# A change to a kernel

A Trainium2 kernel in Tile. Each change is traced through the code before it is run; then its result is given, and at the end why.

## The inputs

From the reference program:

~~~python
D_MODEL = 1024
BATCH = 1
SEQ = 2048
DEPTH = 1
D_INNER = D_MODEL
M_WIDTH = D_INNER // 2
M_HEADS = 4
M_HEAD_DIM = M_WIDTH // M_HEADS
H_WIDTH = D_INNER - M_WIDTH
H_GROUPS = 8
HYENA_ORDER = 2
N_DIR = 2
CHUNK = 128
FILTER_EMB = 33
FILTER_HIDDEN = 64
N_SIN = 3
DECAY_TARGET = 1e-2
FAST_DECAY_PCT = 0.3
SLOW_DECAY_PCT = 1.5
D_FF = 4 * D_MODEL
N_GATE = 2 * N_DIR * M_HEADS
EPS = 1e-6
OFF_MQ = 0
OFF_MK = OFF_MQ + M_WIDTH
OFF_HV = OFF_MK + M_WIDTH
OFF_HX1 = OFF_HV + H_WIDTH
OFF_HX2 = OFF_HX1 + H_WIDTH
N_CONV = OFF_HX2 + H_WIDTH
OFF_MV = N_CONV
OFF_MO = OFF_MV + M_WIDTH
OFF_GATE = OFF_MO + M_WIDTH
N_IN = OFF_GATE + N_GATE
kernel_name = "hybrid_mlstm_hyena_sandwich_block"
_drawn_inputs = setup_inputs
def setup_inputs(seed: int = 0) -> dict:
    key = jax.random.key(seed)
    ks = jax.random.split(key, 32)
    f32 = jnp.float32
    nrm = lambda k, shape, scale: jax.random.normal(k, shape, f32) * scale
    gain = lambda k, n: 1.0 + 0.05 * jax.random.normal(k, (n,), f32)
    i_bias = nrm(ks[6], (M_HEADS,), 0.1)
    f_bias = jnp.linspace(3.0, 6.0, M_HEADS, dtype=f32) + nrm(ks[7], (M_HEADS,), 0.1)
    i_bias_b = nrm(ks[8], (M_HEADS,), 0.1)
    f_bias_b = jnp.linspace(3.0, 6.0, M_HEADS, dtype=f32) + nrm(ks[9], (M_HEADS,), 0.1)
    return {
        "x": jax.random.normal(ks[0], (BATCH, SEQ, D_MODEL), f32),
        "norm_mix_pre": gain(ks[1], D_MODEL),
        "norm_mix_post": gain(ks[2], D_MODEL),
        "norm_mlp_pre": gain(ks[3], D_MODEL),
        "norm_mlp_post": gain(ks[4], D_MODEL),
        "w_in": nrm(ks[5], (D_MODEL, N_IN), D_MODEL ** -0.5),
        "b_gates": jnp.concatenate([i_bias, f_bias, i_bias_b, f_bias_b]),
        "conv_w": nrm(ks[10], (3, N_CONV), 3 ** -0.5),
        "conv_b": nrm(ks[11], (N_CONV,), 0.02),
        "mlstm_norm_w": gain(ks[12], M_WIDTH),
        "hyena_norm_w": gain(ks[13], H_WIDTH),
        "filt_w1": nrm(ks[14], (FILTER_EMB, FILTER_HIDDEN), FILTER_EMB ** -0.5),
        "filt_b1": nrm(ks[15], (FILTER_HIDDEN,), 0.02),
        "filt_w2": nrm(ks[16], (FILTER_HIDDEN, FILTER_HIDDEN), FILTER_HIDDEN ** -0.5),
        "filt_b2": nrm(ks[17], (FILTER_HIDDEN,), 0.02),
        "filt_w3": nrm(ks[18], (FILTER_HIDDEN, FILTER_HIDDEN), FILTER_HIDDEN ** -0.5),
        "filt_b3": nrm(ks[19], (FILTER_HIDDEN,), 0.02),
        "filt_w4": nrm(ks[20], (FILTER_HIDDEN, N_DIR * HYENA_ORDER * H_WIDTH), FILTER_HIDDEN ** -0.5),
        "filt_freq": 1.0 + 0.05 * jax.random.normal(ks[21], (N_SIN, FILTER_HIDDEN), f32),
        "filt_bias": nrm(ks[22], (HYENA_ORDER, H_WIDTH), 0.1),
        "w_out": nrm(ks[23], (D_INNER, D_MODEL), D_INNER ** -0.5),
        "w_mlp_in": nrm(ks[24], (D_MODEL, D_FF), D_MODEL ** -0.5),
        "w_mlp_out": nrm(ks[25], (D_FF, D_MODEL), D_FF ** -0.5),
    }
def setup_inputs(seed=0):
    import zlib
    import numpy as np
    out = dict(_drawn_inputs(seed))
    spreads = {}
    factors = {'filt_bias': 3.608}
    for name, (base, spread) in spreads.items():
        noise = np.random.default_rng([zlib.crc32(name.encode()), seed]).standard_normal(out[name].shape)
        drawn = base * np.exp(spread * noise) if base else spread * noise
        out[name] = __import__('jax').numpy.asarray(drawn.astype(out[name].dtype))
    for name, factor in factors.items():
        out[name] = (out[name] * factor).astype(out[name].dtype)
    return out
~~~

## The kernel

This version passes the check below. Parts that the changes do not touch are left out, as marked.

~~~python
import math
from contextlib import ExitStack
import numpy as np
import concourse.bass as bass
from concourse import mybir
F32 = mybir.dt.float32
F32R = mybir.dt.float32r
AF = mybir.ActivationFunctionType
ALU = mybir.AluOpType
AX = mybir.AxisListType
PSUM = bass.MemoryType.PSUM
DRAM = bass.MemoryType.DRAM
S = 2048
D = 1024
DFF = 4096
# ... lines 16 to 26 stand in the diff
    u = np.ascontiguousarray(x, dtype=np.float32).view(np.uint32).astype(np.uint64)
    u = (u + 0x7FF + ((u >> 12) & 1)) & 0xFFFFF000
    return u.astype(np.uint32).view(np.float32)
def _parts(x):
# ... lines 31 to 34 left out
def host_constants():
    f32 = np.float32
    tp = 2.0 * np.pi
    out = {}
    def half_dft(na):
        a = np.arange(na)[:, None]
        j = np.arange(32)[None]
        re = np.cos(tp * ((a * j) % 64) / 64)
        im = -np.sin(tp * ((a * j) % 64) / 64)
# ... lines 44 to 46 left out
    s1 = np.zeros((128, 2, 128))
    s1i = np.zeros((128, 2, 128))
# ... lines 49 to 52 left out
    for b in range(4):
        q = slice(b * 32, b * 32 + 32)
        s1[q, 0, q] = re
        s1[q, 1, q] = im
        s1i[q, 0, q] = wre.T / 4096
        s1i[q, 1, q] = wim.T / 4096
# ... lines 59 to 117 left out
    hi, lo = math.log(1e-2) / 0.3, math.log(1e-2) / 1.5
# ... lines 119 to 122 left out
    pa, pb = p % 64, p // 64
    out["c_t"] = np.ascontiguousarray(-np.stack([tn[64 * pa + 2 * g + pb] for g in range(32)], axis=1))
    return out
class Builder:
    def __init__(self, nc, tc, io, out):
        self.nc, self.tc, self.io, self.out = nc, tc, io, out
        self.pe, self.dve, self.act, self.pool = nc.tensor, nc.vector, nc.scalar, nc.gpsimd
    def mm3(self, ps, w, x, first, last):
        pe = self.pe
        if not isinstance(x, tuple):
            pe.matmul(ps, w, x, start=first, stop=last)
            return
        pe.matmul(ps, w[1], x[0], start=first, stop=False)
        pe.matmul(ps, w[0], x[1], start=False, stop=False)
        pe.matmul(ps, w[0], x[0], start=False, stop=last)
    def split(self, hi, lo, src, eng_lo=None, eng_hi=None):
        eng_hi = eng_hi or self.act
        if eng_hi is self.act:
            self.act.copy(hi, src)
        else:
            eng_hi.tensor_copy(hi, src)
        (eng_lo or self.dve).tensor_tensor(lo, src, hi.bitcast(F32), ALU.subtract)
    def operand(self, wk, src, name, bufs, eng_lo=None, eng_hi=None):
        if name not in SPLIT:
            return src
        hi = wk.tile(list(src.shape), F32R, tag="hi" + name, name="hi", bufs=bufs)
        lo = wk.tile(list(src.shape), F32R, tag="lo" + name, name="lo", bufs=bufs)
        self.split(hi, lo, src, eng_lo, eng_hi)
        return hi, lo
    def stage_const(self, wk, name, src, shape, bufs):
        parts = name in SPLIT
        t = wk.tile(shape + [256 if parts else 128], F32R if parts else F32, tag="c" + name, name="c" + name, bufs=bufs)
        if parts:
            self.pool.dma_start(t, src)
        else:
            self.load(t, src)
        return t
    @staticmethod
    def pick(name, c):
        return (c[:, 0:128], c[:, 128:256]) if name in SPLIT else c
    @staticmethod
    def skew(n, lag, early, late, cost=1.0):
        held = {}
        for i in range(n + lag):
            if i < n:
                held[i] = early(i)
            if i >= lag:
                late(i - lag, held.pop(i - lag))
            yield cost
    @staticmethod
    def weave(*parts):
        live = [[g, n, 0.0] for g, n in parts]
        while live:
            p = min(live, key=lambda q: q[2] / q[1])
            try:
                p[2] += next(p[0])
            except StopIteration:
                live.remove(p)
    def load(self, out, in_):
        self.nc.sync.dma_start(out, in_)
    def store(self, out, in_):
        self.nc.scalar.dma_start(out, in_)
    def rstd(self, pool, ss, n, w, tag):
        sd = pool.tile([128, w], F32, tag=tag + "_sd", name=tag + "_sd")
        self.act.activation(sd, ss, AF.Sqrt, scale=1.0 / n, bias=self.eps)
        r = pool.tile([128, w], F32, tag=tag + "_r", name=tag + "_r")
        self.dve.reciprocal(r, sd)
        return r
    def build(self):
        tc, nc = self.tc, self.nc
        with ExitStack() as c:
            cp = c.enter_context(tc.tile_pool(name="cp", bufs=1))
            dr = c.enter_context(tc.tile_pool(name="dr", bufs=1, space=DRAM))
# ... lines 196 to 205 left out
            self.ks = [dt([32, 64, 2, 512], f"ks{o}") for o in range(2)]
            self.kn = [dt([1, 512], f"kn{o}") for o in range(2)]
            self.vp = [dt([16, 128, 512], f"vp{i}") for i in range(3)]
            self.qk = [dt([4, 128, S], f"qk{i}") for i in range(2)]
# ... lines 210 to 217 stand in the diff
            with ExitStack() as c2:
                self.weave((self.filters(c2), 100), (self.normalise(c2), 40))
            with ExitStack() as c2:
                self.weave((self.project_hyena(c2), 260), (self.spectra(c2), 50))
            with ExitStack() as c2:
# ... lines 223 to 230 stand in the diff
        hs.close()
        yield from self.gates()
        with ExitStack() as c:
            yield from self.mlstm(c)
    def filters(self, c):
        tc, nc, io = self.tc, self.nc, self.io
        pe, dve, act, pool = self.pe, self.dve, self.act, self.pool
        if True:
            kp = c.enter_context(tc.tile_pool(name="kp", bufs=1, side="right"))
            wk = c.enter_context(tc.tile_pool(name="kwk", bufs=2, side="right"))
            ps = c.enter_context(tc.tile_pool(name="kps", bufs=6, space=PSUM))
            w1 = kp.tile([66, 128], F32, name="w1")
            w23 = kp.tile([128, 2, 128], F32, name="w23")
            pool.memset(w1, 0.0)
            pool.memset(w23, 0.0)
            bf = kp.tile([128, 6], F32, name="bf")
            for i in range(2):
                o = 64 * i
                self.load(w1[33 * i:33 * i + 33, o:o + 64], io["filt_w1"])
                self.load(w23[o:o + 64, 0, o:o + 64], io["filt_w2"])
                self.load(w23[o:o + 64, 1, o:o + 64], io["filt_w3"])
# ... lines 252 to 257 stand in the diff
                for q in range(4):
                    cs = slice(q * 512, q * 512 + 512)
                    rows = 66 if n == 0 else 128
                    if n == 0:
                        self.load(hid[0:66, cs], io["c_z"][:, cs])
                    pt = ps.tile([128, 512], F32, tag="k", name="pt")
                    pe.matmul(pt, w, hid[0:rows, cs], start=True, stop=True)
# ... lines 265 to 276 stand in the diff
            self.load(w4f[0:64], io["filt_w4"][:, 0:1024])
            self.load(w4f[64:128], io["filt_w4"][:, 1024:2048])
            w4 = self.operand(kp, w4f, "w4", 1)
            delta = kp.tile([128, 512], F32, name="delta")
            self.load(delta, io["c_delta"][0].partition_broadcast(128))
            tcol = kp.tile([128, 32], F32, name="tcol")
            self.load(tcol, io["c_t"])
            s1k = self.pick("s1k", self.stage_const(kp, "s1k", io["c_s1k"], [128], 1))
            hv = hid.rearrange("p (a b) -> p b a", b=64)
# ... lines 286 to 292 left out
            def filt(i):
                g, o = divmod(i, 2)
                lg = lt[g % NB]
                if o == 0:
                    for e in range(2):
                        rows = slice(64 * e, 64 * e + 64)
                        src = hv[rows, 2 * g:2 * g + 2, :]
                        hi = lg[0][rows, :, 32 * e:32 * e + 32]
                        dve.tensor_copy(hi, src)
                        if parts:
                            dve.tensor_tensor(lg[1][rows, :, 32 * e:32 * e + 32], src, hi.bitcast(F32), ALU.subtract)
                    ew[g] = wk.tile([128, 512], F32, tag="ew", name="ew")
                    act.activation(ew[g], delta, AF.Exp, scale=tcol[:, g:g + 1])
                lw = tuple(e.rearrange("p b a -> p (b a)") for e in lg)
                pt = ps.tile([128, 512], F32, tag="k", name="pt")
                cs = slice(512 * o, 512 * o + 512)
                if parts:
                    self.mm3(pt, lw, (w4[0][:, cs], w4[1][:, cs]), True, True)
                else:
                    self.mm3(pt, lw[0], w4[:, cs], True, True)
                kt = wk.tile([128, 512], F32, tag="kt", name="kt", bufs=3)
                dve.tensor_tensor(kt, pt, ew[g], ALU.mult)
                if g == 0:
                    fb = wk.tile([1, 512], F32, tag="ew", name="fb")
                    self.load(fb, io["filt_bias"][o:o + 1, :])
                    dve.tensor_tensor(kt[0:1], kt[0:1], fb, ALU.add)
                return self.operand(wk, kt, "s1k", 3, eng_lo=pool)
            def spread(i, x):
                g, o = divmod(i, 2)
                p2 = ps.tile([128, 512], F32, tag="k", name="p2")
                self.mm3(p2, s1k, x, True, True)
                if o == 0:
                    ew["st"] = wk.tile([128, 2, 512], F32, tag="kst", name="kst", bufs=2)
                st = ew["st"]
                act.copy(st[:, o], p2)
                if o == 1:
                    for q in range(4):
                        self.store(self.dk[:, 32 * q + g, :, :], st[32 * q:32 * q + 32])
            ew = {}
            yield from self.skew(64, 2, filt, spread, 1.4)
    def spectra(self, c):
        tc, io = self.tc, self.io
        dve, act, pool = self.dve, self.act, self.pool
        wk = c.enter_context(tc.tile_pool(name="k2", bufs=2, side="right"))
        ps = c.enter_context(tc.tile_pool(name="k2ps", bufs=2, space=PSUM))
        grp = {}
        def read(i):
            j, o = divmod(i, 2)
            if o == 0:
                grp["c"] = self.stage_const(wk, "s2k", io["c_s2k"][j], [128], 2)
                grp["rd"] = wk.tile([128, 2, 512], F32, tag="krd", name="krd")
                self.load(grp["rd"], self.dk[j])
            return grp["c"], self.operand(wk, grp["rd"][:, o, :], "s2k", 2, eng_hi=dve)
        def spectrum(i, cx):
            j, o = divmod(i, 2)
            pt = ps.tile([128, 512], F32, tag="k", name="pt")
            self.mm3(pt, self.pick("s2k", cx[0]), cx[1], True, True)
            so = wk.tile([128, 512], F32, tag="kso", name="kso")
            act.copy(so, pt)
            if j == 0:
                self.store(self.kn[o], so[64:65])
                dve.memset(so[64:65], 0.0)
# ... lines 355 to 370 stand in the diff
            ho = hi[:, 4 * half:4 * half + 4, c0:c0 + 128]
            self.act.copy(ho, pt)
            self.dve.tensor_tensor(lo[:, 4 * half:4 * half + 4, c0:c0 + 128], pt, ho.bitcast(F32), ALU.subtract)
    def normalise(self, c):
        tc, io = self.tc, self.io
        wk = c.enter_context(tc.tile_pool(name="nwk", bufs=2, side="right"))
        ps = c.enter_context(tc.tile_pool(name="nps", bufs=2, space=PSUM))
        wb = wk.tile([128, D], F32, tag="wb", name="wb", bufs=1)
        self.load(wb, io["norm_mix_pre"].partition_broadcast(128))
# ... lines 380 to 382 left out
        for t in range(16):
            xt = wk.tile([128, D], F32, tag="xt", name="xt", bufs=2)
            self.load(xt, io["x"][0, 128 * t:128 * t + 128, :])
            xn = self.norm_tile(wk, xt, wb, "pre")
            self.transpose_split(ps, xn, *self.hn[t // 4], 128 * (t % 4))
            yield 2.0
    def weights(self, wk, c0, n):
        wv = self.io["w_in"].rearrange("(k p) c -> p k c", p=128)
        out = []
        for q in range(2):
            wf = wk.tile([128, 4, n], F32, tag="wf", name="wf")
            self.load(wf, wv[:, 4 * q:4 * q + 4, c0:c0 + n])
            w = [wk.tile([128, 4, n], F32R, tag=f"w{e}", name=f"w{e}", bufs=4) for e in range(2)]
            self.split(w[0], w[1], wf)
            out.append(w)
        return lambda k: (out[k // 4][0][:, k % 4, :], out[k // 4][1][:, k % 4, :])
    def project_hyena(self, c):
        tc, nc, io = self.tc, self.nc, self.io
        pe, dve, act, pool = self.pe, self.dve, self.act, self.pool
        hn, cw = self.hn, self.cw
        wk = c.enter_context(tc.tile_pool(name="pwk", bufs=2, side="right"))
        ps = c.enter_context(tc.tile_pool(name="pps", bufs=4, space=PSUM))
        pt2 = c.enter_context(tc.tile_pool(name="ptr", bufs=2, space=PSUM))
        grp = {}
        def block(i):
            ct, b = 8 + i // 4, i % 4
            if b == 0:
                grp["w"] = self.weights(wk, 128 * ct, 128)
# ... lines 411 to 428 left out
        def turn(i, yp):
# ... lines 430 to 433 left out
            for hg in range(4):
# ... lines 435 to 437 left out
                st = wk.tile([128, 4, 128], F32, tag="vst", name="vst")
# ... lines 439 to 441 left out
    def project_rest(self, c):
        tc, nc, io = self.tc, self.nc, self.io
        pe, dve, act, pool = self.pe, self.dve, self.act, self.pool
        hn, cw = self.hn, self.cw
        ps = c.enter_context(tc.tile_pool(name="pps2", bufs=3, space=PSUM))
        wk = c.enter_context(tc.tile_pool(name="rwk", bufs=2, side="right"))
# ... lines 448 to 458 left out
        for ct in range(8):
            w = self.weights(wk, 128 * ct, 128)
            us = []
# ... lines 462 to 487 left out
        grp = {}
# ... lines 489 to 498 left out
        def turn(i, yc):
# ... lines 500 to 503 left out
            st = wk.tile([128, 4, 128], F32, tag="vst", name="vst")
            dve.tensor_copy(st, pt)
            c0 = 128 * (ct % 4)
            self.store(self.vo[ct // 4][512 * b:512 * b + 512, c0:c0 + 128].rearrange("(q p) c -> p q c", p=128), st)
        yield from self.skew(32, 1, block, turn, 5.6)
    def gates(self):
        tc, nc, io, dt = self.tc, self.nc, self.io, self.dt
# ... lines 511 to 514 left out
        with ExitStack() as c:
            gp = c.enter_context(tc.tile_pool(name="gp", bufs=1))
            ps = c.enter_context(tc.tile_pool(name="gps", bufs=1, space=PSUM))
            T = lambda name, shape=(128, 128): gp.tile(list(shape), F32, name=name)
# ... lines 519 to 523 left out
            for kind in range(2):
                g = T(f"gin{kind}")
                for d in range(2):
                    r0 = d * 8 + kind * 4
# ... lines 528 to 557 left out
            st = T("st", (128, 2))
            dve.tensor_copy(st[:, 0:1], bc[:, 127:128])
            dve.tensor_tensor(st[:, 1:2], bc[:, 127:128], cm[:, 127:128], ALU.add)
            self.store(st_d, st)
# ... lines 562 to 565 left out
            dve.tensor_tensor_scan(mr[:, 1:17], sr[:, :, 0], sr[:, :, 1], 0.0, ALU.add, ALU.max)
            ms = T("ms", (128, 2))
            for i in range(2):
                self.store(m_d[i], mr[:, i:i + 16])
                self.load(ms[:, i:i + 1], m_d[i].rearrange("a c -> (a c)").unsqueeze(1))
# ... lines 571 to 574 left out
            act.activation(quant[:, 1, :], mt, AF.Exp, scale=-1.0, bias=ms[:, 0:1])
            dve.tensor_tensor(tmp, bc, mt, ALU.add)
            act.activation(quant[:, 2, :], tmp, AF.Exp, scale=-1.0)
            dve.tensor_tensor(gm, bc[:, 127:128], ms[:, 1:2], ALU.subtract)
            act.activation(quant[:, 3, :], r, AF.Exp, bias=gm)
            dve.tensor_scalar(quant[:, 3, :], quant[:, 3, :], KSCALE, None, ALU.mult)
            act.activation(dc, gm, AF.Exp, bias=ms[:, 0:1])
            self.store(de_d, dc)
            self.load(self.decay, de_d.rearrange("a b -> (a b)").partition_broadcast(128))
# ... lines 584 to 595 left out
            mo = T("mo")
            dve.tensor_copy(mo, pt)
            self.store(self.mrow, mo)
            yield 5.0
# ... lines 600 to 618 stand in the diff
        def weighted(d, g):
            pt = ps.tile([128, 4, 128], F32, tag="kt", name="ptk")
            for i in range(4):
# ... lines 622 to 624 left out
            c0 = 64 * d + 16 * h + 4 * g
            dve.tensor_tensor(kw, pt, self.qt[:, 3, c0:c0 + 4].unsqueeze(2).to_broadcast([128, 4, 128]), ALU.mult)
# ... lines 627 to 629 left out
        for step in range(15):
# ... lines 631 to 633 left out
            for d in range(2):
                ch = step if d == 0 else 15 - step
                pv = ps.tile([128, 129], F32, tag="kv", name="pv", bufs=2)
                pe.matmul(pv, kws[d, ch // 4][:, ch % 4, :], v[:, ch, :], start=True, stop=True)
                col = 64 * d + 16 * h + step
                nxt = ch + 1 if d == 0 else ch - 1
# ... lines 640 to 648 stand in the diff
            g, i = divmod(ch, 4)
            if i == 0:
                mb = grp["mb"] = wk.tile([128, 2, 4, 128], F32, tag="mb", name="mb", bufs=2)
# ... lines 652 to 657 stand in the diff
            cs = slice(128 * ch, 128 * ch + 128)
            for d in range(2):
                col = 64 * d + 16 * h + ch
                act.activation(mb[:, d, i, :], mb[:, d, i, :], AF.Exp, scale=-1.0, bias=self.qt[:, 0, col:col + 1])
            pS = ps.tile([128, 128], F32, tag="kt", name="pS")
            pe.matmul(pS, k[:, cs], q[:, cs], start=True, stop=True)
            pm = wk.tile([128, 2, 128], F32, tag="pm", name="pm", bufs=4)
            dve.scalar_tensor_tensor(pm, pS.unsqueeze(1).to_broadcast([128, 2, 128]), KSCALE, mb[:, :, i, :],
                                     ALU.mult, ALU.mult)
            pb = ps.tile([128, 2, 129], F32, tag="kv", name="pb", bufs=2)
            bs = wk.tile([128, 2, 129], F32, tag="bs", name="bs", bufs=4)
            for d in range(2):
                col = 64 * d + 16 * h + ch
                pe.matmul(pb[:, d, :], q[:, cs], sts[d][:, ch, :], start=True, stop=True)
# ... lines 672 to 680 stand in the diff
            num = grp["num"]
            pa = ps.tile([128, 2, 129], F32, tag="ab", name="pa")
            for d in range(2):
                pe.matmul(pa[:, d, :], pm[:, d, :], v[:, ch, :], start=True, stop=True)
            dve.tensor_tensor(num[:, i], pa, bs, ALU.add)
# ... lines 686 to 690 left out
            dve.scalar_tensor_tensor(den, nd, -1.0, nd, ALU.mult, ALU.max)
            dve.tensor_tensor(den, den, ex, ALU.max)
            dve.reciprocal(den, den)
            nv = num[:, :, :, 0:128]
# ... lines 695 to 701 stand in the diff
            sq = wk.tile([128, 4, 128], F32, tag="sq", name="sq", bufs=1)
            act.activation(sq, ht[:, 4 * g:4 * g + 4, :], AF.Square)
# ... lines 704 to 710 stand in the diff
        wk, ps = pools
        d1 = [dt([32, 128, 512], f"d1{o}") for o in range(2)]
        d2 = [dt([32, 128, 512], f"d2{o}") for o in range(2)]
        s1 = self.stage_const(wk, "s1", io["c_s1"], [128, 2], 1)
        s1i = self.stage_const(wk, "s1i", io["c_s1i"], [128, 2], 1)
        def bank(name):
            return ps.tile([128, 512], F32, tag="h", name=name)
        def pair(tag, bufs=2):
            return wk.tile([128, 2, 512], F32, tag=tag, name=tag, bufs=bufs)
        def first(o, h, u):
            st = pair("st")
            for r in range(2):
                pt = bank("p1")
                self.mm3(pt, self.pick("s1", s1[:, r]), u, True, True)
                act.copy(st[:, r, :], pt)
            for b in range(4):
                r0 = 32 * b + 2 * h
                self.store(d1[o][:, r0:r0 + 2, :], st[32 * b:32 * b + 32])
        def fetch(h):
            ut = wk.tile([128, 512], F32, tag="us", name="ut")
            self.load(ut, self.vp[0][h])
            return self.operand(wk, ut, "s1", 2, eng_lo=pool)
        yield from self.skew(16, 1, fetch, lambda h, u: first(0, h, u), 1.7)
        for o in range(2):
            grp = {}
            def product(j):
                e = j % 2
                if e == 0:
                    grp["rd"] = pair("rd")
                    self.load(grp["rd"], d1[o][j:j + 2].rearrange("j p c -> p j c"))
                c2 = self.stage_const(wk, "s2", io["c_s2"][j], [128], 2)
                ci = self.stage_const(wk, "s2i", io["c_s2i"][j], [128], 5)
# ... lines 743 to 747 left out
                x = self.operand(wk, grp["rd"][:, e, :], "s2", 2)
                pu = bank("pu")
                self.mm3(pu, self.pick("s2", c2), x, True, True)
                us = wk.tile([128, 512], F32, tag="us", name="us")
                act.activation(us[0:64], pu[64:128], AF.Copy, scale=-1.0)
                act.copy(us[64:128], pu[0:64])
                zz = wk.tile([128, 512], F32, tag="zz", name="zz", bufs=4)
                dve.tensor_tensor(zz, pu, kk[:, 0, :], ALU.mult)
                dve.tensor_tensor(us, us, kk[:, 1, :], ALU.mult)
                pool.tensor_tensor(zz, zz, us, ALU.add)
                return ci, self.operand(wk, zz, "s2i", 4)
            def back(j, cx):
                e = j % 2
                if e == 0:
                    grp["so"] = pair("st")
                so = grp["so"]
                pi = bank("pi")
                self.mm3(pi, self.pick("s2i", cx[0]), cx[1], True, True)
                act.copy(so[:, e, :], pi)
                if e == 1:
# ... lines 768 to 802 stand in the diff
            junk = wk.tile([128, 512], F32, tag="junk2", name="junk2", bufs=1)
            self.act.activation(junk, src[e], AF.Square, accum_out=ss[:, e:e + 1])
        s1 = wk.tile([128, 1], F32, tag=tag + "s1", name="ps1")
        self.dve.tensor_tensor(s1, ss[:, 0:1], ss[:, 1:2], ALU.add)
        r = self.rstd(wk, s1, D, 1, tag)
        for e in range(2):
# ... lines 809 to 838 stand in the diff
                for e in range(2):
                    cs = slice(512 * e, 512 * e + 512)
                    for k in range(8):
                        self.mm3(po[e], (yh[0][:, k, :], yh[1][:, k, :]), (wo[0][:, k, cs], wo[1][:, k, cs]),
# ... lines 843 to 850 stand in the diff
        with ExitStack() as c:
            wp = c.enter_context(tc.tile_pool(name="mwp", bufs=1))
            wk = c.enter_context(tc.tile_pool(name="mlwk", bufs=2))
            ps = c.enter_context(tc.tile_pool(name="mlps", bufs=2, space=PSUM))
            wb = wp.tile([128, D], F32, name="wb1")
            self.load(wb, io["norm_mlp_pre"].partition_broadcast(128))
# ... lines 857 to 914 stand in the diff
def kernel(**inputs):
    import concourse.bacc as _bacc
    import concourse.tile as _tile
    from concourse.bass_utils import run_bass_kernel_spmd as _run
    nc = _bacc.Bacc("TRN2", target_bir_lowering=False, num_devices=1)
    arrays, io = {}, {}
    host = {n: np.ascontiguousarray(inputs[n]) for n in _INS}
    host.update(host_constants())
    for name, a in host.items():
        full = f"in_{name}_dram"
        arrays[full] = a
        io[name] = nc.dram_tensor(full, a.shape, mybir.dt.from_np(a.dtype), kind="ExternalInput").ap()
    out = nc.dram_tensor("out_0_dram", (1, S, D), F32, kind="ExternalOutput").ap()
# ... lines 928 to 931 left out
~~~

## The check

Each version is built for the chip and then run in the instruction-level simulator with its race detector on. The run must end, and the outputs must be finite and agree with the reference within bounds. A version can fail by a data race, a semaphore race, a deadlock, NaN or inf, wrong values, a read of memory that it has not written, or a refusal by the build. The simulator fills memory that was never written with NaN and refuses most reads of bytes that still belong to an earlier tile. Tile gives a tile its slot at its first write; tiles of one tag take their slots in the order in which the code first writes them, while other ready work may be reordered; a deadlock over slots is found when the kernel is built.

## Change 1, to the kernel above

~~~diff
--- before.py
+++ after.py
@@ -16,11 +16,8 @@
 NIN = 3600
 EPS = 1e-6
 KSCALE = 128.0 ** -0.5
-PI_IN = 3.1415925
 MAGIC = 12582912.0
-TWO_PI_1 = 6.28125
-TWO_PI_2 = 0.0019350051879882812
-TWO_PI_3 = 3.0199159819567e-07
+TWO_PI = 6.283185005187988
 BIG = 1e30
 SPLIT = {"s1k", "w4", "s2k"}
 def _round_f32r(x):
@@ -210,8 +207,8 @@
             self.vo = [dt([S, 512], f"vo{i}") for i in range(2)]
             self.gd = dt([16, S], "gd")
             self.mrow = dt([128, 128], "mrow")
-            self.y = dt([S, D], "y")
-            self.x1 = dt([S, D], "x1")
+            self.ym = dt([S, 512], "ym")
+            self.x1 = dt([16, 128, D], "x1")
             hs = c.enter_context(ExitStack())
             hp = hs.enter_context(tc.tile_pool(name="hp", bufs=1))
             self.hn = [[hp.tile([128, 8, 512], F32R, name=f"hn{b}{e}") for e in range(2)] for b in range(4)]
@@ -223,8 +220,10 @@
                 hyp = (c2.enter_context(tc.tile_pool(name="hwk", bufs=2, side="right")),
                        c2.enter_context(tc.tile_pool(name="hps", bufs=4, space=PSUM)))
                 self.weave((self.chain(hs), 500), (self.hyena(hyp), 221))
-            self.out_proj()
-            self.mlp()
+            hp = c.enter_context(tc.tile_pool(name="hmp", bufs=1))
+            hm = self.hm_tiles(hp)
+            self.out_proj(hm)
+            self.mlp(hp, hm)
     def chain(self, hs):
         with ExitStack() as c:
             yield from self.project_rest(c)
@@ -252,6 +251,7 @@
                 for n in range(3):
                     self.load(bf[o:o + 64, n:n + 1], io[f"filt_b{n + 1}"].unsqueeze(1))
                     self.load(bf[o:o + 64, 3 + n:4 + n], io["filt_freq"][n].unsqueeze(1))
+            dve.tensor_scalar(bf[:, 3:6], bf[:, 3:6], 1.0 / (2.0 * math.pi), None, ALU.mult)
             hid = kp.tile([128, S], F32, name="hid")
             for n in range(3):
                 w = w1 if n == 0 else w23[:, n - 1, :]
@@ -265,12 +265,9 @@
                     yv = wk.tile([128, 512], F32, tag="kt", name="yv", bufs=3)
                     dve.tensor_scalar(yv, pt, bf[:, n:n + 1], bf[:, 3 + n:4 + n], ALU.add, ALU.mult)
                     kv = wk.tile([128, 512], F32, tag="ew", name="kv")
-                    dve.tensor_scalar(kv, yv, 1.0 / (2.0 * math.pi), MAGIC, ALU.mult, ALU.add)
-                    dve.tensor_scalar(kv, kv, MAGIC, None, ALU.subtract)
-                    for cst in (TWO_PI_1, TWO_PI_2, TWO_PI_3):
-                        dve.scalar_tensor_tensor(yv, kv, -cst, yv, ALU.mult, ALU.add)
-                    dve.tensor_scalar(yv, yv, PI_IN, -PI_IN, ALU.min, ALU.max)
-                    act.activation(hid[:, cs], yv, AF.Sin)
+                    dve.tensor_scalar(kv, yv, MAGIC, None, ALU.add)
+                    dve.scalar_tensor_tensor(yv, kv, MAGIC, yv, ALU.subtract, ALU.subtract)
+                    act.activation(hid[:, cs], yv, AF.Sin, scale=-TWO_PI)
                     yield 1.0
             dve.memset(hid[64:128, 0:1], 0.0)
             w4f = wk.tile([128, 1024], F32, name="w4f", tag="kst", bufs=2)
@@ -355,16 +352,16 @@
             for e in range(2):
                 self.store(self.ks[o][j, :, e, :], so[64 * e:64 * e + 64])
         yield from self.skew(64, 1, read, spectrum, 0.7)
-    def norm_tile(self, wk, xt, wb, tag):
+    def norm_tile(self, wk, xt, wb, tag, bufs=2):
         ss = wk.tile([128, 1], F32, tag=tag + "ss", name="ss")
-        xn = wk.tile([128, D], F32, tag=tag + "xn", name="xn")
+        xn = wk.tile([128, D], F32, tag=tag + "xn", name="xn", bufs=bufs)
         self.act.activation(xn, xt, AF.Square, accum_out=ss)
         r = self.rstd(wk, ss, D, 1, tag)
         self.dve.scalar_tensor_tensor(xn, xt, r, wb, ALU.mult, ALU.mult)
         return xn
-    def transpose_split(self, ps, xn, hi, lo, c0, tag="tp"):
+    def transpose_split(self, ps, xn, hi, lo, c0, bufs=2):
         for half in range(2):
-            pt = ps.tile([128, 4, 128], F32, tag=tag, name="ptp")
+            pt = ps.tile([128, 4, 128], F32, tag="tp", name="ptp", bufs=bufs)
             for q in range(4):
                 k = 4 * half + q
                 self.pe.transpose(pt[:, q, :], xn[:, 128 * k:128 * k + 128], self.eye)
@@ -600,19 +597,25 @@
     def mlstm(self, c):
         self.mwk = c.enter_context(self.tc.tile_pool(name="mwk", bufs=2))
         self.mps = c.enter_context(self.tc.tile_pool(name="mps", bufs=1, space=PSUM))
+        heads = [self.mlstm_states(h) for h in range(4)]
+        self.mhead = {}
+        yield from heads[0]
         for h in range(4):
-            yield from self.mlstm_head(h)
-    def mlstm_head(self, h):
+            nxt = heads[h + 1] if h < 3 else iter(())
+            for cost in self.mlstm_outputs(h):
+                yield cost + next(nxt, 0.0)
+            yield from nxt
+    def mlstm_states(self, h):
         nc, wk, ps = self.nc, self.mwk, self.mps
         pe, dve, act, pool = self.pe, self.dve, self.act, self.pool
-        q = wk.tile([128, S], F32, tag="q", name="q", bufs=1)
-        self.load(q, self.qk[0][h])
-        k = wk.tile([128, S], F32, tag="k", name="k", bufs=1)
+        q = wk.tile([128, S], F32, tag="q", name="q")
+        k = wk.tile([128, S], F32, tag="k", name="k")
         self.load(k, self.qk[1][h])
-        v = wk.tile([128, 16, 129], F32, tag="v", name="v", bufs=1)
+        v = wk.tile([128, 16, 129], F32, tag="v", name="v")
         self.load(v[:, :, 0:128], self.vo[0][:, 128 * h:128 * h + 128].rearrange("(c p) d -> p c d", p=128))
         pool.memset(v[:, :, 128:129], 1.0)
-        sts = [wk.tile([128, 16, 129], F32, tag=f"st{d}", name=f"st{d}", bufs=1) for d in range(2)]
+        self.load(q, self.qk[0][h])
+        sts = [wk.tile([128, 16, 129], F32, tag=f"st{d}", name=f"st{d}") for d in range(2)]
         pool.memset(sts[0][:, 0, :], 0.0)
         pool.memset(sts[1][:, 15, :], 0.0)
         kws = {}
@@ -640,9 +643,12 @@
                 dve.scalar_tensor_tensor(sts[d][:, nxt, :], sts[d][:, ch, :], self.decay[:, col:col + 1], pv,
                                          ALU.mult, ALU.add)
             yield 0.7
+        self.mhead[h] = q, k, v, sts
+    def mlstm_outputs(self, h):
+        nc, wk, ps = self.nc, self.mwk, self.mps
+        pe, dve, act, pool = self.pe, self.dve, self.act, self.pool
+        q, k, v, sts = self.mhead.pop(h)
         ht = wk.tile([128, 16, 128], F32, tag="ht", name="ht", bufs=1)
-        o = wk.tile([128, 16, 128], F32, tag="o", name="o", bufs=1)
-        self.load(o, self.vo[1][:, 128 * h:128 * h + 128].rearrange("(c p) d -> p c d", p=128))
         mv = self.mrow.rearrange("(d r) t -> d r t", d=2)
         grp = {}
         def scores(ch):
@@ -652,6 +658,8 @@
                 for d in range(2):
                     r0 = 16 * h + 4 * g
                     self.load(mb[:, d], mv[d, r0:r0 + 4, :].partition_broadcast(128))
+                o = grp["o"] = wk.tile([128, 4, 128], F32, tag="o", name="o")
+                self.load(o, self.vo[1][512 * g:512 * g + 512, 128 * h:128 * h + 128].rearrange("(c p) d -> p c d", p=128))
                 pool.affine_select(mb[:, 0], mb[:, 0], [[0, 4], [1, 128]], ALU.is_ge, BIG, base=0, channel_multiplier=-1)
                 pool.affine_select(mb[:, 1], mb[:, 1], [[0, 4], [-1, 128]], ALU.is_ge, BIG, base=0, channel_multiplier=1)
             mb = grp["mb"]
@@ -672,9 +680,9 @@
             for d in range(2):
                 col = 64 * d + 16 * h + ch
                 act.activation(bs[:, d, :], pb[:, d, :], AF.Copy, scale=self.qt[:, 1, col:col + 1])
-            return pm, bs
+            return pm, bs, grp["o"]
         def values(ch, pb):
-            pm, bs = pb
+            pm, bs, o = pb
             g, i = divmod(ch, 4)
             if i == 0:
                 grp["num"] = wk.tile([128, 4, 2, 129], F32, tag="num", name="num", bufs=2)
@@ -695,7 +703,7 @@
             dve.tensor_tensor(nv, nv, den.unsqueeze(3).to_broadcast([128, 4, 2, 128]), ALU.mult)
             hs = ht[:, 4 * g:4 * g + 4, :]
             pool.tensor_tensor(hs, num[:, :, 0, 0:128], num[:, :, 1, 0:128], ALU.add)
-            pool.tensor_tensor(hs, hs, o[:, 4 * g:4 * g + 4, :], ALU.mult)
+            pool.tensor_tensor(hs, hs, o, ALU.mult)
         yield from self.skew(16, 2, scores, values, 1.1)
         ss = wk.tile([128, 16], F32, tag="ss", name="ss")
         for g in range(4):
@@ -704,7 +712,7 @@
             dve.tensor_reduce(ss[:, 4 * g:4 * g + 4], sq, AX.X, ALU.add)
         r = self.rstd(wk, ss, 128, 16, "mr")
         dve.tensor_tensor(ht, ht, r.unsqueeze(2).to_broadcast([128, 16, 128]), ALU.mult)
-        self.store(self.y[:, 128 * h:128 * h + 128].rearrange("(c p) d -> p c d", p=128), ht)
+        self.store(self.ym[:, 128 * h:128 * h + 128].rearrange("(c p) d -> p c d", p=128), ht)
     def hyena(self, pools):
         nc, io, tc, dt = self.nc, self.io, self.tc, self.dt
         pe, dve, act, pool = self.pe, self.dve, self.act, self.pool
@@ -768,35 +776,22 @@
                     for b in range(4):
                         self.store(d2[o][:, 32 * b + j - 1:32 * b + j + 1, :], so[32 * b:32 * b + 32])
             yield from self.skew(32, 3, product, back, 1.7)
+            if o == 1:
+                self.d2 = d2[1]
+                return
             def gate(h):
                 rd = pair("rd")
                 self.load(rd, d2[o][2 * h:2 * h + 2].rearrange("r p c -> p r c"))
                 xg = wk.tile([128, 512], F32, tag="us", name="xg")
-                self.load(xg, self.vp[1 + o][h])
+                self.load(xg, self.vp[1][h])
                 py = bank("py")
                 for r in range(2):
                     x = self.operand(wk, rd[:, r, :], "s1i", 2)
                     self.mm3(py, self.pick("s1i", s1i[:, r]), x, r == 0, r == 1)
                 zt = wk.tile([128, 512], F32, tag="zz", name="zt", bufs=4)
                 dve.tensor_tensor(zt, py, xg, ALU.mult)
-                return self.operand(wk, zt, "s1", 2, eng_lo=pool) if o == 0 else zt
-            def again(h, u):
-                if o == 0:
-                    first(1, h, u)
-                    return
-                zt = u
-                sq = wk.tile([128, 512], F32, tag="us", name="sq")
-                act.activation(sq, zt, AF.Square)
-                ss = wk.tile([128, 8], F32, tag="hss", name="hss")
-                dve.tensor_reduce(ss, sq.rearrange("p (g c) -> p g c", c=64), AX.X, ALU.add)
-                rr = self.rstd(wk, ss, 64, 8, "hr")
-                yt = wk.tile([128, 8, 64], F32, tag="zz", name="yt", bufs=4)
-                dve.tensor_tensor(yt, zt.rearrange("p (g c) -> p g c", c=64),
-                                  rr.unsqueeze(2).to_broadcast([128, 8, 64]), ALU.mult)
-                yv = self.y.rearrange("(a h b) c -> h b a c", a=32, h=16)
-                for b in range(4):
-                    self.store(yv[h, b][:, 512:1024], yt[32 * b:32 * b + 32].rearrange("p g c -> p (g c)"))
-            yield from self.skew(16, 2, gate, again, 2.6 if o else 3.4)
+                return self.operand(wk, zt, "s1", 2, eng_lo=pool)
+            yield from self.skew(16, 2, gate, lambda h, u: first(1, h, u), 3.4)
     def post(self, wk, src, wb, res, out_t, tag):
         ss = wk.tile([128, 2], F32, tag=tag + "ss", name="pss")
         for e in range(2):
@@ -809,30 +804,59 @@
             cs = slice(512 * e, 512 * e + 512)
             self.dve.scalar_tensor_tensor(out_t[:, cs], src[e], r, wb[:, cs], ALU.mult, ALU.mult)
         self.pool.tensor_tensor(out_t, out_t, res, ALU.add)
-    def out_proj(self):
+    def rows(self, ap, h):
+        v = ap.rearrange("(a h b) c -> h b a c", a=32, h=16)
+        return [v[h, b] for b in range(4)]
+    def out_proj(self, hm):
         tc, nc, io = self.tc, self.nc, self.io
         pe, dve, act, pool = self.pe, self.dve, self.act, self.pool
         with ExitStack() as c:
             wp = c.enter_context(tc.tile_pool(name="owp", bufs=1))
             wk = c.enter_context(tc.tile_pool(name="owk", bufs=2))
             ps = c.enter_context(tc.tile_pool(name="ops", bufs=2, space=PSUM))
+            s1i = self.stage_const(wp, "s1i", io["c_s1i"], [128, 2], 1)
             wo = [wp.tile([128, 8, D], F32R, name=f"wo{e}") for e in range(2)]
             wb = wp.tile([128, D], F32, name="wbo")
             self.load(wb, io["norm_mix_post"].partition_broadcast(128))
-            yw = wp.tile([128, D], F32, name="yw")
-            self.load(yw[:, 0:512], io["mlstm_norm_w"].partition_broadcast(128))
-            self.load(yw[:, 512:1024], io["hyena_norm_w"].partition_broadcast(128))
-            for k in range(8):
-                wf = wk.tile([128, D], F32, tag="wf", name="wf")
+            wb1 = wp.tile([128, D], F32, name="wbm")
+            self.load(wb1, io["norm_mlp_pre"].partition_broadcast(128))
+            yw = wp.tile([128, 8], F32, name="yw")
+            for i, n in enumerate(("mlstm_norm_w", "hyena_norm_w")):
+                self.load(yw[:, 4 * i:4 * i + 4], io[n].rearrange("(k p) -> p k", p=128))
+            def weight(k):
+                wf = wk.tile([128, D], F32, tag="x1", name="wf")
                 self.load(wf, io["w_out"][128 * k:128 * k + 128, :])
-                self.split(wo[0][:, k, :], wo[1][:, k, :], wf, eng_lo=pool)
-            for t in range(16):
-                rows = slice(128 * t, 128 * t + 128)
-                yt = wk.tile([128, D], F32, tag="yt", name="yt")
-                self.load(yt, self.y[rows, :])
+                act.activation(wo[0][:, k, :], wf, AF.Copy, scale=yw[:, k:k + 1])
+                dve.scalar_tensor_tensor(wo[1][:, k, :], wf, yw[:, k:k + 1], wo[0][:, k, :].bitcast(F32),
+                                         ALU.mult, ALU.subtract)
+            def gate(h):
+                if h < 4:
+                    weight(2 * h)
+                    weight(2 * h + 1)
+                rd = wk.tile([128, 2, 512], F32, tag="rd", name="rd")
+                self.load(rd, self.d2[2 * h:2 * h + 2].rearrange("r p c -> p r c"))
+                xg = wk.tile([128, 512], F32, tag="xg", name="xg")
+                self.load(xg, self.vp[2][h])
+                yt = wk.tile([128, D], F32, tag="yt", name="yt", bufs=3)
+                for b, src in enumerate(self.rows(self.ym, h)):
+                    self.load(yt[32 * b:32 * b + 32, 0:512], src)
+                py = ps.tile([128, 512], F32, tag="py", name="py", bufs=1)
+                for r in range(2):
+                    x = self.operand(wk, rd[:, r, :], "s1i", 2)
+                    self.mm3(py, self.pick("s1i", s1i[:, r]), x, r == 0, r == 1)
+                zt = yt[:, 512:1024]
+                dve.tensor_tensor(zt, py, xg, ALU.mult)
+                act.activation(xg, zt, AF.Square)
+                ss = wk.tile([128, 8], F32, tag="hss", name="hss")
+                dve.tensor_reduce(ss, xg.rearrange("p (g c) -> p g c", c=64), AX.X, ALU.add)
+                rr = self.rstd(wk, ss, 64, 8, "hr")
+                zg = zt.rearrange("p (g c) -> p g c", c=64)
+                pool.tensor_tensor(zg, zg, rr.unsqueeze(2).to_broadcast([128, 8, 64]), ALU.mult)
+                return yt
+            def project(h, yt):
                 xt = wk.tile([128, D], F32, tag="xt", name="xt")
-                self.load(xt, io["x"][0, rows, :])
-                pool.tensor_tensor(yt, yt, yw, ALU.mult)
+                for b, src in enumerate(self.rows(io["x"][0], h)):
+                    self.load(xt[32 * b:32 * b + 32, :], src)
                 yh = [wk.tile([128, 8, 128], F32R, tag=f"yh{e}", name=f"yh{e}") for e in range(2)]
                 self.transpose_split(ps, yt, yh[0], yh[1], 0)
                 po = [ps.tile([128, 512], F32, tag=f"po{e}", name=f"po{e}") for e in range(2)]
@@ -843,8 +867,20 @@
                                  k == 0, k == 7)
                 x1 = wk.tile([128, D], F32, tag="x1", name="x1")
                 self.post(wk, po, wb, xt, x1, "po")
-                self.store(self.x1[rows, :], x1)
-    def mlp(self):
+                self.store(self.x1[h], x1)
+                return self.norm_tile(wk, x1, wb1, "mp", 1) if h < 8 else None
+            def prepare(h, xn):
+                if h < 8:
+                    self.transpose_split(ps, xn, *hm[h // 4], 128 * (h % 4))
+            yts, xns = {}, {}
+            for i in range(18):
+                if i < 16:
+                    yts[i] = gate(i)
+                if 1 <= i < 17:
+                    xns[i - 1] = project(i - 1, yts.pop(i - 1))
+                if i >= 2:
+                    prepare(i - 2, xns.pop(i - 2))
+    def mlp(self, hp, hm):
         tc, nc, io = self.tc, self.nc, self.io
         pe, dve, act, pool = self.pe, self.dve, self.act, self.pool
         FC = 2
@@ -857,58 +893,72 @@
             wb2 = wp.tile([128, D], F32, name="wb2")
             self.load(wb2, io["norm_mlp_post"].partition_broadcast(128))
             w1v = io["w_mlp_in"].rearrange("(k p) f -> p k f", p=128)
+            def up(fc, hm):
+                gh, gl, w2 = [], [], []
+                for f in range(FC):
+                    ff = fc * FC + f
+                    wf = wk.tile([128, 8, 128], F32, tag="wf", name="wf")
+                    self.load(wf, w1v[:, :, 128 * ff:128 * ff + 128])
+                    w1 = [wk.tile([128, 8, 128], F32R, tag=f"w1{e}", name=f"w1{e}") for e in range(2)]
+                    self.split(w1[0], w1[1], wf, eng_lo=pool)
+                    wf = wk.tile([128, D], F32, tag="wf", name="wf2")
+                    self.load(wf, io["w_mlp_out"][128 * ff:128 * ff + 128, :])
+                    w2.append([wk.tile([128, D], F32R, tag=f"w2{f}{e}", name=f"w2{e}", bufs=1 + (f == 0))
+                               for e in range(2)])
+                    self.split(w2[f][0], w2[f][1], wf, eng_lo=pool)
+                    gh.append(wk.tile([128, 1024], F32R, tag=f"gh{f}", name="gh", bufs=1 + (f == 0)))
+                    gl.append(wk.tile([128, 1024], F32R, tag=f"gl{f}", name="gl", bufs=1 + (f == 0)))
+                    for b in range(2):
+                        cs = slice(512 * b, 512 * b + 512)
+                        pt = ps.tile([128, 512], F32, tag="h1", name="h1")
+                        for k in range(8):
+                            self.mm3(pt, (w1[0][:, k, :], w1[1][:, k, :]), (hm[b][0][:, k, :], hm[b][1][:, k, :]),
+                                     k == 0, k == 7)
+                        rl = wk.tile([128, 512], F32, tag="rl", name="rl")
+                        act.activation(rl, pt, AF.Relu)
+                        dve.tensor_tensor(rl, rl, rl, ALU.mult)
+                        self.split(gh[f][:, cs], gl[f][:, cs], rl)
+                return gh, gl, w2
+            def down(fc, t, g, acc):
+                gh, gl, w2 = g
+                ts = slice(128 * t, 128 * t + 128)
+                for e in range(2):
+                    cs = slice(512 * e, 512 * e + 512)
+                    po = ps.tile([128, 512], F32, tag="mo", name="mo", bufs=3)
+                    for f in range(FC):
+                        self.mm3(po, (gh[f][:, ts], gl[f][:, ts]), (w2[f][0][:, cs], w2[f][1][:, cs]),
+                                 f == 0, f == FC - 1)
+                    if fc == 0:
+                        dve.tensor_copy(acc[t][:, e, :], po)
+                    else:
+                        dve.tensor_tensor(acc[t][:, e, :], acc[t][:, e, :], po, ALU.add)
+            def finish(h, acc):
+                xt = wk.tile([128, D], F32, tag="xt", name="xr", bufs=1)
+                self.load(xt, self.x1[h])
+                ot = wk.tile([128, D], F32, tag="mpxn", name="ot")
+                self.post(wk, (acc[:, 0, :], acc[:, 1, :]), wb2, xt, ot, "fo")
+                for b, dst in enumerate(self.rows(self.out[0], h)):
+                    self.store(dst, ot[32 * b:32 * b + 32, :])
+            def prepare(h, hm):
+                xt = wk.tile([128, D], F32, tag="xt", name="xt", bufs=1)
+                self.load(xt, self.x1[h])
+                xn = self.norm_tile(wk, xt, wb, "mp")
+                self.transpose_split(ps, xn, *hm[(h % 8) // 4], 128 * (h % 4), bufs=1)
+            n = 32 // FC
             for half in range(2):
-                hm = [wp.tile([128, 8, 1024], F32R, tag=f"hm{e}", name=f"hm{e}") for e in range(2)]
-                acc = wp.tile([128, 8, 2, 512], F32, tag="acc", name="acc")
-                for t in range(8):
-                    r0 = 1024 * half + 128 * t
-                    xt = wk.tile([128, D], F32, tag="xt", name="xt", bufs=1)
-                    self.load(xt, self.x1[r0:r0 + 128, :])
-                    xn = self.norm_tile(wk, xt, wb, "mp")
-                    self.transpose_split(ps, xn, hm[0], hm[1], 128 * t)
-                for fc in range(32 // FC):
-                    gh, gl, w2 = [], [], []
-                    for f in range(FC):
-                        ff = fc * FC + f
-                        wf = wk.tile([128, 8, 128], F32, tag="wf", name="wf")
-                        self.load(wf, w1v[:, :, 128 * ff:128 * ff + 128])
-                        w1 = [wk.tile([128, 8, 128], F32R, tag=f"w1{e}", name=f"w1{e}") for e in range(2)]
-                        self.split(w1[0], w1[1], wf, eng_lo=pool)
-                        wf = wk.tile([128, D], F32, tag="wf", name="wf2")
-                        self.load(wf, io["w_mlp_out"][128 * ff:128 * ff + 128, :])
-                        w2.append([wk.tile([128, D], F32R, tag=f"w2{f}{e}", name=f"w2{e}", bufs=1 + (f == 0)) for e in range(2)])
-                        self.split(w2[f][0], w2[f][1], wf, eng_lo=pool)
-                        gh.append(wk.tile([128, 1024], F32R, tag=f"gh{f}", name="gh", bufs=1 + (f == 0)))
-                        gl.append(wk.tile([128, 1024], F32R, tag=f"gl{f}", name="gl", bufs=1 + (f == 0)))
-                        for b in range(2):
-                            cs = slice(512 * b, 512 * b + 512)
-                            pt = ps.tile([128, 512], F32, tag="h1", name="h1")
-                            for k in range(8):
-                                self.mm3(pt, (w1[0][:, k, :], w1[1][:, k, :]), (hm[0][:, k, cs], hm[1][:, k, cs]),
-                                         k == 0, k == 7)
-                            rl = wk.tile([128, 512], F32, tag="rl", name="rl")
-                            act.activation(rl, pt, AF.Relu)
-                            dve.tensor_tensor(rl, rl, rl, ALU.mult)
-                            self.split(gh[f][:, cs], gl[f][:, cs], rl)
+                acc = [wp.tile([128, 2, 512], F32, tag=f"acc{t}", name=f"acc{t}") for t in range(8)]
+                for fc in range(n):
+                    g = up(fc, hm)
+                    if fc == n - 1 and half == 0:
+                        hm = self.hm_tiles(hp)
+                        for t in range(8):
+                            prepare(8 + t, hm)
                     for t in range(8):
-                        ts = slice(128 * t, 128 * t + 128)
-                        for e in range(2):
-                            cs = slice(512 * e, 512 * e + 512)
-                            po = ps.tile([128, 512], F32, tag="mo", name="mo", bufs=3)
-                            for f in range(FC):
-                                self.mm3(po, (gh[f][:, ts], gl[f][:, ts]), (w2[f][0][:, cs], w2[f][1][:, cs]),
-                                         f == 0, f == FC - 1)
-                            if fc == 0:
-                                dve.tensor_copy(acc[:, t, e, :], po)
-                            else:
-                                dve.tensor_tensor(acc[:, t, e, :], acc[:, t, e, :], po, ALU.add)
-                for t in range(8):
-                    r0 = 1024 * half + 128 * t
-                    xt = wk.tile([128, D], F32, tag="xt", name="xr", bufs=1)
-                    self.load(xt, self.x1[r0:r0 + 128, :])
-                    ot = wk.tile([128, D], F32, tag="mpxn", name="ot")
-                    self.post(wk, (acc[:, t, 0, :], acc[:, t, 1, :]), wb2, xt, ot, "fo")
-                    self.store(self.out[0, r0:r0 + 128, :], ot)
+                        down(fc, t, g, acc)
+                        if fc == n - 1:
+                            finish(8 * half + t, acc[t])
+    def hm_tiles(self, hp):
+        return [[hp.tile([128, 8, 512], F32R, tag=f"hm{b}{e}", name=f"hm{b}{e}") for e in range(2)] for b in range(2)]
 _INS = ["x", "norm_mix_pre", "norm_mix_post", "norm_mlp_pre", "norm_mlp_post", "w_in", "b_gates", "conv_w", "conv_b",
         "mlstm_norm_w", "hyena_norm_w", "filt_w1", "filt_b1", "filt_w2", "filt_b2", "filt_w3", "filt_b3", "filt_w4",
         "filt_freq", "filt_bias", "w_out", "w_mlp_in", "w_mlp_out"]
~~~

### Trace

**Step 1. Diff inventory.**
- Constants: three-part 2π becomes `TWO_PI`; `PI_IN` goes.
- DRAM: `y` becomes `ym` [S, 512]; `x1` becomes [16, 128, D].
- `build`: pool `hmp` with tags `hm{b}{e}`; `out_proj(hm)`, `mlp(hp, hm)`.
- Filters: `bf[:, 3:6]` scaled by 1/2π, new range reduction, `Sin` with scale.
- `norm_tile` and `transpose_split`: a `bufs` argument.
- mLSTM: split into states and outputs; `q`, `k`, `v`, `st0`, `st1` double-buffered; `o` per group of four chunks.
- Hyena: second gate moves to `out_proj`, through `self.d2`.
- `out_proj`: permuted rows, weights scaled by `yw`, three-phase loop, tags `x1`, `rd`, `xg`, `yt`, `py`.
- `mlp`: `up`, `down`, `finish`, `prepare`; `acc{t}` tiles.

**Step 2. Sine.** Does the reduction keep sign and range? `yv = (pt + b) * f/2π` is in turns. `kv = yv + MAGIC` rounds to an integer plus 1.5·2^23. `(kv - MAGIC) - yv` is minus the fraction, and `scale=-TWO_PI` restores the sign. At the extreme, 0.5 · 6.283185005 = 3.1415925, the old clamp. The `bf` scaling stands after both loads of the columns and before the layer loop. The values are right.

**Step 3. mLSTM weaving.** Head 0 states run first. During outputs(h), states(h+1) advance. Two heads of `q`, `k`, `v`, `st` are live, with `bufs` 2. States(h+2) first write after the last instruction of outputs(h) is in the code, so the slot wait points backwards. `self.mhead[h]` is set at the end of states, and states(h+1) is exhausted before outputs(h+1) pops it. The load of `q` moved below `v`, but its first reader is `pe.matmul(pS, k[:, cs], q[:, cs])` in outputs.

**Step 4. The `o` ring.** o(g) is loaded at scores(4g). values(4g+3) comes at iteration 4g+5, after o(g+1) at 4g+4 and before o(g+2) at 4g+8. Two slots suffice, and `pm, bs, o = pb` carries the right tile. PSUM tags `kt` and `kv` are filled and drained between yields, as far as the printed lines show. Banks: kt 1, kv 2, ab 1, plus hyena's 4, makes 8.

**Step 5. Rows and permutation.** `rows` gives row 64a + 4h + b at partition 32b + a, the mapping of the removed hyena store. `x`, `ym` and `out` all use it. `x1[h]` holds the permuted tile, and the MLP works row by row, so `finish(8 * half + t)` restores order. `ym` stores from all four heads precede `out_proj` in the code, and Tile tracks the dependency.

**Step 6. `out_proj` space.** hmp: 4 · 16384 = 65536 bytes. owp: 1024 + 65536 + 8192 + 32 = 74784. owk: x1 8192, rd 8192, xg 4096, yt 12288, xt 8192, yh 16384, junk2 2048, mpxn 4096, together 63488, plus about 640 for small tiles. Sum 204448 against about 208 KiB. The remaining 8,400 or so must hold `cp`, whose full list is left out; the printed users such as `eye`, `qt` and `decay` are small. The total cannot be closed exactly. PSUM: py 1, tp 2, po0 2, po1 2 = 7 banks.

**Step 7. Scaled weights.** Does the folding of the norm gains hold? `yw[:, 4*i:4*i+4]` from `"(k p) -> p k"` puts mLSTM gains in k = 0..3 and hyena gains in k = 4..7, matching the contraction rows `w_out[128k + p]`. A ScalarE Copy with a [128,1] scale and a VectorE `scalar_tensor_tensor`, all in SBUF, are legal forms. Algebra is fine.

**Step 8. Who writes `wo` before its first read?** Formerly a loop over `range(8)` filled all of `wo` before any tile. Now the only writers are in `weight(k)`, called by
`if h < 4: weight(2 * h); weight(2 * h + 1)` inside `gate(h)`. The reader is in `project`, `for k in range(8): self.mm3(po[e], ..., (wo[0][:, k, cs], wo[1][:, k, cs])`.

Running the loop `for i in range(18)`:
- i = 0: gate(0) writes k = 0, 1. No project.
- i = 1: gate(1) writes k = 2, 3. Then `1 <= i < 17` holds and project(0) reads k = 0..7.
- i = 2: gate(2) writes k = 4, 5. project(1) reads k = 0..7, with 6, 7 unwritten.
- i = 3: gate(3) writes k = 6, 7. project(2) is complete.

So project(0) reads `wo[e][:, 4:8, :]`, 2048 · 4 = 16384 bytes... the count is 4 slices · 1024 elements · 4 B = 16384 bytes per partition in each of the two parts, with no earlier write.

**Step 9. Can reordering supply the write?** Tile orders accesses by the order in which the code records them. A read recorded before a write gives a write-after-read dependency, holding gate(2)'s write behind project(0)'s matmul. It gives no read-after-write edge. `wo` has one `wp` tile per e and is never filled elsewhere. No memset or other call to `weight` exists in the printed function; the left-out lines sit inside `project`'s `mm3` call and elsewhere, not between gate and project. Nothing closes this one.

**Step 10. How it shows.** The bytes under k = 4..7 belonged to earlier pools' tiles (`hn`, `mwk`) or were never written. Reading them is refused. Either way the first event is the read itself, in the k = 4 matmul of project(0), before any output exists.

**Step 11. MLP, briefly.** The new `hm` for the second half is written after `up(15, hm)` is recorded, so its one slot is free once those matmuls end; `down` does not read `hm`. `acc{t}` of half 1 follows `finish` of half 0. PSUM: h1 2, mo 3, tp 1 = 6. SBUF is about 194 KiB plus `cp`. `mpxn` has two slots, each use self-contained. These hold.

**Step 12. Weighing.** The filter, mLSTM, permutation and MLP parts close. The certain fault, on every schedule, is the weight preparation spread over gates 0..3 while projection starts after gate 1. The forecast is a read of unwritten memory at project(0), k = 4, and the space margin in `out_proj` is a smaller, unsettled risk.

Verdict before the run: it reads memory that it has not written, or goes out of bounds (chance of passing: 3 in 100).

### Result

The version read memory that it had not written, or went out of bounds.

~~~text
RuntimeError: Attempt to read data for sbuf tensor wo0_11508 (id: 1838) accessed memory that's potentially conflicting with
  - kw0_10780 (line 627, 
~~~

## Trying a fix

Step 8 found this fault: project(0) reads k = 4..7 of `wo` unwritten. `wo0_11508` is that tile, and the conflicting `kw0_10780` (line 627, likely the left-out `kw` tile line) is step 10's stale `mwk` memory. The message is cut. Gates 0 and 1 must write all eight slices.

~~~diff
--- before.py
+++ after.py
@@ -831,7 +831,7 @@
                                          ALU.mult, ALU.subtract)
             def gate(h):
-                if h < 4:
-                    weight(2 * h)
-                    weight(2 * h + 1)
+                if h < 2:
+                    for k in range(4 * h, 4 * h + 4):
+                        weight(k)
                 rd = wk.tile([128, 2, 512], F32, tag="rd", name="rd")
                 self.load(rd, self.d2[2 * h:2 * h + 2].rearrange("r p c -> p r c"))
~~~

gate(0) writes k = 0..3 and gate(1) k = 4..7, both recorded before project(0), so every `wo` read gains an earlier write. Tile sizes and slot counts stay, and the run reached a simulated read, so space fitted. All eight `wf` tiles now precede the first `x1` tile in their two-slot tag, each use self-contained. The one-slot `mpxn`, written in project before prepare reads its predecessor, and the values of the MLP remain the risks. Chance of passing: 89 in 100.

The patched version passed the check.

The run confirms that the patched version passes the check; it was not run on a chip. The patch cures the fault and keeps the weight preparation spread over gates, giving up only its part in gates 2 and 3. The cause's "Gates 0 and 1 must write all eight slices" is too strong: any placement recorded before project(0) would serve. Its reading of line 627 rests on a left-out line.

## Why change 1 failed

The rule comes from the code and the message: a read recorded before its write gets no producer, only a write that must follow it.

Before the change, `for k in range(8):` filled all of `wo` ahead of `for t in range(16):`, so every slice had its writer recorded before any reader.

By the code, a chip would multiply leftover bytes into row groups h = 0 and 1 (not run).

The trace in hindsight. Step 8 decided it, by running i = 0 to 3 and listing which `wo` slices exist at each project; step 9 rightly rejected reordering as a rescue. Step 9 is wrong that left-out lines sit inside `project`'s `mm3` call: the kernel and the diff together print that call whole, so no hidden line there could write `wo`. Step 8 first writes 2048 · 4 = 16384, where that product is 8192; the count it then gives, 4 · 1024 · 4 = 16384, is right. Step 10 left open whether the bytes were unwritten or another tile's; the message settles the latter for the reported read. Step 6 could not close the space total because the list for `cp` is left out. Its printed sums recount correctly to 204448 bytes, and the patched version, which alters no tile's size or slot count, shows that the build accepts the total. Step 4's claim about PSUM drains rested partly on left-out lines; the patched version met no objection there.

To carry over. When a preparation loop is spread over the early trips of a pipelined loop, list for the first consumer which slices have been written by then; a consumer that contracts over all slices needs the whole loop recorded before it.
